# A change to a kernel

A Trainium2 kernel in Tile. Each change is traced through the code before it is run; then its result is given, and at the end why.

## The inputs

From the reference program:

~~~python
D_MODEL = 1024
BATCH = 1
SEQ = 512
DEPTH = 1
HEAD_DIM = 64
MIX_WIDTH = D_MODEL
NSA_HEADS = MIX_WIDTH // 2 // HEAD_DIM
NSA_KV_HEADS = 2
SWA_HEADS = MIX_WIDTH // 2 // HEAD_DIM
SWA_KV_HEADS = 2
CMP_BLOCK = 32
CMP_STRIDE = 16
CMP_HIDDEN = 256
SEL_BLOCK = 64
SEL_TOPK = 16
SEL_Q_CHUNK = 64
NSA_WINDOW = 512
SWA_WINDOW = 128
BAND_BLOCK = 128
N_NSA_BRANCHES = 3
D_FF = 2816
NORM_EPS = 1e-6
NEG_INF = -1e30
FORCE_SCORE = 1e9
ATTN_SCALE = HEAD_DIM ** -0.5
PROJ_SPLITS = (NSA_HEADS * HEAD_DIM, 2 * N_NSA_BRANCHES * NSA_KV_HEADS * HEAD_DIM, N_NSA_BRANCHES * NSA_HEADS, SWA_HEADS * HEAD_DIM, 2 * SWA_KV_HEADS * HEAD_DIM)
PROJ_WIDTH = sum(PROJ_SPLITS)
DEPTH_2 = 2
CHUNK = 64
LEFT_CHUNKS = 8
BAND_CHUNKS = LEFT_CHUNKS + 1
BAND = BAND_CHUNKS * CHUNK
MIX_WIDTH_2 = D_MODEL
RWKV_WIDTH = MIX_WIDTH_2 // 2
ATT_WIDTH = MIX_WIDTH_2 - RWKV_WIDTH
RWKV_HEADS = RWKV_WIDTH // HEAD_DIM
ATT_HEADS = ATT_WIDTH // HEAD_DIM
DECAY_LORA = 64
AAA_LORA = 64
GATE_LORA = 128
def setup_inputs(seed=0):
    out = dict(first_inputs(seed))
    for name, value in second_inputs(seed + 1).items():
        if name != "x":
            out[name + "_2"] = value
    return out
def setup_inputs(seed=0):
    import zlib
    import numpy as np
    out = dict(_drawn_inputs(seed))
    spreads = {}
    factors = {'cmp_k_pos': 3.849,
     'cmp_k_b1': 64.0,
     'cmp_v_b1': 8.0,
     'swa_sinks': 2.908,
     'l0_a0_2': 3.654,
     'l0_k_k_2': 11.519,
     'l0_lnx_b_2': 6.613,
     'l1_pw1_b_2': 7.057,
     'l1_dw_b_2': 3.859,
     'l1_ln_b_2': 7.562,
     'l1_pw2_b_2': 4.779}
    for name, (base, spread) in spreads.items():
        noise = np.random.default_rng([zlib.crc32(name.encode()), seed]).standard_normal(out[name].shape)
        drawn = base * np.exp(spread * noise) if base else spread * noise
        out[name] = jnp.asarray(drawn.astype(out[name].dtype))
    for name, factor in factors.items():
        out[name] = (out[name] * factor).astype(out[name].dtype)
    return out
~~~

## The kernel

This version passes the check below. Parts that the changes do not touch are left out, as marked.

~~~python
from contextlib import ExitStack, contextmanager
import numpy as np
import concourse.bass as bass
import concourse.tile as tile
from concourse import mybir
from concourse._compat import with_exitstack
F32 = mybir.dt.float32
F32R = mybir.dt.float32r
AF = mybir.ActivationFunctionType
ALU = mybir.AluOpType
AX = mybir.AxisListType
PSUM = bass.MemoryType.PSUM
P = 128
T = 512
D = 1024
KT = 8
HD = 64
def f32(ap):
    return ap.bitcast(F32)
class Weights:
    NR, NS, COLS = 3, 3, 1024
    def __init__(self, K, plan):
        self.K, self.plan = K, plan
        self.i = self.loaded = self.split = 0
        self.free = [False] * len(plan)
        p = K.wpool
        self.raw = [p.tile([P, self.COLS], F32, name=f"wraw{i}") for i in range(self.NR)]
# ... lines 28 to 32 left out
    def _load(self):
        j = self.loaded
        self.loaded += 1
        w = self._view(self.raw, j)
        for c0, ap in self.plan[j][3]:
            self.K.nc.sync.dma_start(out=w[:, :, c0:c0 + ap.shape[2]], in_=ap)
    def _split(self):
        j = self.split
        self.split += 1
        w, h, l = (self._view(r, j) for r in (self.raw, self.hi, self.lo))
        self.K.nc.scalar.activation(h, w, AF.Copy)
        self.K.nc.vector.tensor_tensor(l, w, f32(h), op=ALU.subtract)
    def prefetch(self, ahead):
        n = len(self.plan)
        while self.loaded < min(self.split + self.NR, n):
            self._load()
        while self.split < min(self.i + 1 + ahead, n):
            if self.split >= self.NS and not self.free[self.split - self.NS]:
                assert self.split > self.i, "panel still in use"
# ... lines 52 to 55 left out
    def get(self, key, kt, n, parts, ahead=1):
        j = self.i
        assert kt * n <= self.COLS, (key, kt, n)
        assert self.plan[j][:3] == (key, kt, n), (self.plan[j][:3], key, kt, n)
        self.prefetch(ahead)
        self.i += 1
        return self._view(self.hi, j), self._view(self.lo, j), j
    def done(self, j):
        self.free[j] = True
    def busy(self):
        return self.i >= self.NS and not self.free[self.i - self.NS]
class Recorder(Weights):
    def __init__(self):
        self.plan, self.free, self.i = [], [], 0
    def get(self, key, kt, n, parts, ahead=1):
        self.plan.append((key, kt, n, parts))
        self.free.append(False)
        self.i += 1
        return Null(), Null(), self.i - 1
# ... lines 75 to 85 left out
class Dry:
    def __init__(self, K):
        self.K = K
    def __enter__(self):
# ... lines 90 to 96 left out
        K.W = Recorder()
        return K.W
# ... lines 99 to 105 left out
def rows(ap, r0, kt, c0, n):
    return ap[r0:r0 + kt * P, c0:c0 + n].rearrange("(k p) n -> p k n", p=P)
# ... lines 108 to 110 left out
def merge(*items):
    live = [[g, 0.0, tot] for g, tot in items]
    while live:
# ... lines 114 to 118 left out
def chain(*gens):
    for g in gens:
        yield from g
def pipeline(batches, stages):
    n = len(stages)
    for step in range(len(batches) + n - 1):
        live = [stages[s](batches[step - s]) for s in reversed(range(n)) if 0 <= step - s < len(batches)]
        while live:
            for g in list(live):
                try:
                    yield next(g)
                except StopIteration:
                    live.remove(g)
class AttnHelp:
    def split_half(self, dst, src, half):
        nc = self.nc
        a = slice(half * HD, half * HD + HD)
        b = slice(HD - half * HD, P - half * HD)
        nc.scalar.activation(dst[a], src[a], AF.Copy)
        nc.vector.tensor_tensor(dst[b], src[a], f32(dst[a]), op=ALU.subtract)
    def dup_half(self, hh, ll, src, half):
        nc = self.nc
        a = slice(half * HD, half * HD + HD)
        b = slice(HD - half * HD, P - half * HD)
        nc.scalar.activation(hh[a], src[a], AF.Copy)
        nc.scalar.activation(hh[b], src[a], AF.Copy)
        nc.vector.tensor_tensor(ll[a], src[a], f32(hh[a]), op=ALU.subtract)
        nc.vector.tensor_tensor(ll[b], src[a], f32(hh[a]), op=ALU.subtract)
# ... lines 147 to 155 left out
    def pv(self, o, items, pool, width=512):
# ... lines 157 to 159 left out
        for i in range(n + 1):
            cur = None
            if i < n:
# ... lines 163 to 171 left out
                nc.vector.tensor_tensor(tl[:kp, :w], ps[:kp, :w], f32(th[:kp, :w]), op=ALU.subtract)
                cur = (th[:kp, :w], tl[:kp, :w], v, first, last, dst)
                yield 113 * len(parts)
            if prev is not None:
# ... lines 176 to 178 left out
                yield 432
            prev = cur
    def pv_out(self, dst, o, pool):
# ... lines 182 to 184 left out
        lo, hi = slice(0, HD), slice(HD, P)
# ... lines 186 to 189 left out
    def split(self, hi, lo, src):
        self.nc.scalar.activation(hi, src, AF.Copy)
        self.nc.vector.tensor_tensor(lo, src, f32(hi), op=ALU.subtract)
    def values(self, ps, cols, dst, rcol):
        nc = self.nc
        src = ps[:, cols].rearrange("p (a d) -> p a d", d=HD)
        nc.scalar.activation(dst[:, :, 0:HD], src, AF.Copy, scale=rcol)
        nc.vector.scalar_tensor_tensor(dst[:, :, HD:P], src, rcol, f32(dst[:, :, 0:HD]),
                                       op0=ALU.mult, op1=ALU.subtract)
    def gemm_tokens(self, key, w, colsets, width, kstep, evac):
        nc = self.nc
        ps = [self.pool_ps("s"), self.pool_ps("s"), self.pool_ps("t"), self.pool_ps("t")]
        for k0 in range(0, KT, kstep):
            parts, c0 = [], 0
            for c, n in colsets:
                parts.append((c0, rows(w, k0 * P, kstep, c, n)))
                c0 += n
            wh, wl, pid = self.W.get((key, k0), kstep, width, parts)
            for t in range(4):
                s = slice(t * P, (t + 1) * P)
                for k in range(kstep):
                    a, b = self.xh[k0 + k][:, s], self.xl[k0 + k][:, s]
                    o = ps[t][:, :width]
                    nc.tensor.matmul(o, lhsT=a, rhs=wh[:, k, :], start=k0 + k == 0, stop=False)
                    nc.tensor.matmul(o, lhsT=a, rhs=wl[:, k, :], start=False, stop=False)
                    nc.tensor.matmul(o, lhsT=b, rhs=wh[:, k, :], start=False, stop=k0 + k == KT - 1)
                if t == 3:
                    self.W.done(pid)
                yield kstep * 3 * width * 0.42
        for t in range(4):
            evac(t, ps[t])
class Mix1(AttnHelp):
    NSA_Q, CMP, KS, VS, KW, VW, GATE, SWA_Q, SWA_K, SWA_V = (
        0, 512, 768, 896, 1024, 1152, 1280, 1304, 1816, 1944)
    def mix1(self, feed):
        nc, ins = self.nc, self.ins
        w_in, w_out = ins["w_mix_in"], ins["w_mix_out"]
        with self.tc.tile_pool(name="m1", bufs=1) as pool, self.bank_pool("m1", s=2, t=2, o=1):
            self.mp = pool
            self.mix1_consts()
            def proj(name, col, outs, evac):
                return self.gemm([((name, m), KT, [(0, rows(w_in, 0, KT, col + i * P, P))], m)
                                  for i, m in enumerate(outs)], self.xh, self.xl, evac)
            qs, kb, kk, raw = {}, {}, {}, {}
# ... lines 234 to 256 left out
            def evac_raw(m, ps):
                raw[m] = pool.tile([P, T], F32, name=f"raw{m}")
                nc.vector.tensor_tensor(raw[m], ps, self.R, op=ALU.mult)
            def evac_v(t, ps):
                rc = self.Rc[:, t:t + 1]
                self.values(ps, slice(0, 256), V[t][:, 0:4, :], rc)
                self.values(ps, slice(280, 408), V[t][:, 4:6, :], rc)
# ... lines 264 to 268 left out
            def rest():
                yield from proj("raw", self.CMP, range(2), evac_raw)
                yield from proj("ks", self.KS, [0], evac_kk)
                yield from proj("kw", self.KW, [1], evac_kk)
            merge((self.swa(qb, kb, V, ob), 21000), (rest(), 21000))
            drain(proj("qa", self.NSA_Q, range(4), evac_q))
            for i in range(4):
                self.split(self.xh[i], self.xl[i], ob[:, i, :])
            oa = pool.tile([P, 4, T], F32, name="of", bufs=1)
            ah, al = {}, {}
            def split_group(g):
                for i in (2 * g, 2 * g + 1):
                    ah[i] = pool.tile([P, T], F32R, name=f"q{2 * i}")
                    al[i] = pool.tile([P, T], F32R, name=f"q{2 * i + 1}")
                    self.split(ah[i], al[i], oa[:, i, :])
            def out_proj(n, r0, oh, ol, feed=None):
# ... lines 285 to 288 left out
                        feed(m)
                return self.gemm([(("o" + n, m), 4, [(0, rows(w_out, r0, 4, m * P, P))], m) for m in range(KT)],
                                 oh, ol, evac, False)
            merge((chain(self.compress(raw, qs), self.nsa(qs, kk, V, gates, oa, split_group)), 90000),
                  (out_proj("b", 512, self.xh, self.xl), 21000))
            drain(out_proj("a", 0, ah, al, feed))
    def mix1_consts(self):
        nc, pool, ins = self.nc, self.mp, self.ins
        self.qscale = pool.tile([P, 4], F32, name="qscale")
        self.sl8 = pool.tile([P, 8], F32, name="sl8")
        for h in range(8):
            nc.vector.memset(self.qscale[(h % 2) * HD:(h % 2) * HD + HD, h // 2:h // 2 + 1], 2.0 ** (h - 2))
            nc.vector.memset(self.sl8[:, h:h + 1], 2.0 ** -(h + 1))
        self.dist = pool.tile([P, T], F32, name="dist")
        nc.gpsimd.iota(self.dist, pattern=[[1, T]], base=-384, channel_multiplier=-1,
                       allow_small_or_imprecise_dtypes=True)
        nc.gpsimd.affine_select(out=self.dist, in_=self.dist, pattern=[[-1, T]], base=384, channel_multiplier=1,
                                compare_op=ALU.is_ge, fill=-1e34)
        self.distw = pool.tile([P, 256], F32, name="distw")
        nc.gpsimd.affine_select(out=self.distw, in_=self.dist[:, 256:], pattern=[[1, 256]], base=-1,
                                channel_multiplier=-1, compare_op=ALU.is_ge, fill=-1e34)
        self.distc = pool.tile([P, 4, 31], F32, name="distc")
        nc.gpsimd.iota(self.distc, pattern=[[-P, 4], [16, 31]], base=31, channel_multiplier=-1,
                       allow_small_or_imprecise_dtypes=True)
        nc.gpsimd.affine_select(out=self.distc, in_=self.distc, pattern=[[P, 4], [-16, 31]], base=-31,
                                channel_multiplier=1, compare_op=ALU.is_ge, fill=-1e34)
        self.sinks = self.vec_at("sinks")
        self.nsink = pool.tile([P, 8], F32, name="nsink")
        nc.vector.tensor_scalar(self.nsink, self.sinks, -1.0, None, op0=ALU.mult)
        self.cw = {}
        for n in "kv":
            b1 = pool.tile([62, 256], F32, name=f"cb1{n}")
            src = ins[f"cmp_{n}_b1"]
            nc.scalar.dma_start(out=b1, in_=bass.AP(tensor=src.tensor, offset=src.offset, ap=[[0, 62], [1, 256]]))
            w2 = pool.tile([P, 2, HD], F32, name=f"cw2{n}")
            nc.scalar.dma_start(out=w2, in_=rows(ins[f"cmp_{n}_w2"], 0, 2, 0, HD))
            self.cw[n] = (b1, w2)
    def swa(self, qs, kb, V, of):
        nc, pool = self.nc, self.mp
        st = {}
        def s_scores(b):
            g, qt = b
            k0 = max(qt - 1, 0)
            n = (qt - k0 + 1) * P
            nm = pool.tile([P, 4], F32, name="nm", bufs=3)
            l = pool.tile([P, 4], F32, name="l", bufs=3)
            pr = []
            for r in range(4):
                h = 4 * g + r
                p = pool.tile([P, T], F32, name="p", bufs=8)
                ps = self.pool_ps("s")
                ks = slice(k0 * P, k0 * P + n)
                self.scores(ps[:, :n], qs[h][:, qt * P:(qt + 1) * P], kb[g][0][:, ks], kb[g][1][:, ks])
                self.softmax_part(p[:, :n], ps[:, :n], self.distw[:, 256 - n:], -2.0 ** -(h + 1),
                                  self.nsink[:, h:h + 1], nm[:, r:r + 1], l[:, r:r + 1])
                pr.append(p)
                yield 222
            e = pool.tile([P, 4], F32, name="es", bufs=3)
            nc.vector.tensor_tensor(e, nm, self.sinks[:, 4 * g:4 * g + 4], op=ALU.add)
            nc.scalar.activation(e, e, AF.Exp)
            nc.vector.tensor_tensor(l, l, e, op=ALU.add)
            nc.vector.reciprocal(l, l)
            for r in range(4):
                nc.gpsimd.tensor_scalar(pr[r][:, :n], pr[r][:, :n], l[:, r:r + 1], 1.0, op0=ALU.mult, op1=ALU.mult)
            st[b] = (k0, n, pr)
        def s_pv(b):
            g, qt = b
            k0, n, pr = st.pop(b)
            o = self.pool_ps("o")
            nk = n // P
            yield from self.pv(o, [([p[:, i * P:(i + 1) * P] for p in pr], V[k0 + i][:, 4 + g, :], P,
                                    i == 0, i == nk - 1) for i in range(nk)], pool)
            qsl = slice(qt * P, (qt + 1) * P)
            self.pv_out(of[:, 2 * g:2 * g + 2, qsl], o, pool)
        yield from pipeline([(g, qt) for g in range(2) for qt in range(4)], [s_scores, s_pv])
    def compress(self, raw, qs):
        nc, pool, ins = self.nc, self.mp, self.ins
        N = 62
        kc = {}
        for i, n in enumerate("kv"):
            b1, w2 = self.cw[n]
# ... lines 370 to 399 stand in the diff
            yield 0
            pst = self.pool_ps("t")
            uT = pool.tile([P, 2, N], F32, name="cuT", bufs=2)
            for c in range(2):
                nc.tensor.transpose(pst[:, c * N:(c + 1) * N], u[:, c * P:(c + 1) * P], self.ident[:N, :N])
            nc.vector.tensor_copy(uT.rearrange("p a b -> p (a b)"), pst[:, :2 * N])
            yield 200
            ps2 = self.pool_ps("t")
            if n == "k":
                for c in range(2):
                    nc.tensor.matmul(ps2[:HD, :N], lhsT=w2[:, c, :], rhs=uT[:, c, :], start=c == 0, stop=c == 1)
                t = pool.tile([P, N], F32, name="ckt")
                nc.scalar.activation(t[:HD], ps2[:HD, :N], AF.Copy)
                hh = pool.tile([P, N], F32R, name="ckh")
                ll = pool.tile([P, N], F32R, name="ckl")
                self.dup_half(hh, ll, t, 0)
            else:
                vc = pool.tile([31, 2, P], F32R, name="cv")
                for g in range(2):
                    for c in range(2):
                        nc.tensor.matmul(ps2[:31, g * HD:(g + 1) * HD], lhsT=uT[:, c, g * 31:(g + 1) * 31],
                                         rhs=w2[:, c, :], start=c == 0, stop=c == 1)
                src = ps2[:31, :P].rearrange("p (g d) -> p g d", g=2)
                nc.scalar.activation(vc[:, :, 0:HD], src, AF.Copy)
                nc.vector.tensor_tensor(vc[:, :, HD:P], src, f32(vc[:, :, 0:HD]), op=ALU.subtract)
                self.cmp_v = vc
            yield 200
        pc = self.cmp_p = [pool.tile([P, 2, 8, 32], F32, name=f"kbh{i}") for i in range(2)]
        for h in range(8):
            g = h // 4
            ps = self.pool_ps("s")
            cs = slice(g * 31, g * 31 + 31)
            nc.tensor.matmul(ps[:31, :], lhsT=hh[:, cs], rhs=qs[h], start=True, stop=False)
            nc.tensor.matmul(ps[:31, :], lhsT=ll[:, cs], rhs=qs[h], start=False, stop=True)
            t = pool.tile([P, T], F32, name="p", bufs=8)
            nc.scalar.activation(t[:31], ps[:31], AF.Copy)
            pst = self.pool_ps("t")
            for qt in range(4):
                nc.tensor.transpose(pst[:, qt * 32:qt * 32 + 31], t[:31, qt * P:(qt + 1) * P], self.ident[:31, :31])
            pst = pst[:, 0:P].rearrange("p (a b) -> p a b", a=4)
            for i in range(2):
                nc.vector.tensor_tensor(pc[i][:, :, h, 0:31], pst[:, 2 * i:2 * i + 2, 0:31],
                                        self.distc[:, 2 * i:2 * i + 2, :], op=ALU.add)
                nc.vector.tensor_scalar(pc[i][:, :, h, 0:31], pc[i][:, :, h, 0:31], 2.0 ** -(h + 1), None, op0=ALU.mult)
            yield 700
    def cmp_softmax(self, gates):
        nc, pool = self.nc, self.mp
        for qt in range(4):
            p = self.cmp_p[qt // 2][:, qt % 2, :, 0:31]
            m = pool.tile([P, 8], F32, name="cm", bufs=2)
            l = pool.tile([P, 8], F32, name="cl", bufs=2)
            bc = lambda x: x.unsqueeze(2).to_broadcast([P, 8, 31])
            nc.vector.tensor_reduce(m, p, axis=AX.X, op=ALU.max)
            nc.vector.tensor_scalar(m, m, -1e30, None, op0=ALU.max)
            nc.vector.tensor_tensor(p, p, bc(m), op=ALU.subtract)
            nc.scalar.activation(p, p, AF.Exp)
            nc.vector.tensor_reduce(l, p, axis=AX.X, op=ALU.add)
            nc.vector.tensor_scalar(l, l, 1e-30, None, op0=ALU.max)
            nc.vector.reciprocal(l, l)
            nc.vector.tensor_tensor(l, l, gates[:, qt, bass.ds(0, 8, step=3)], op=ALU.mult)
            nc.vector.tensor_tensor(p, p, bc(l), op=ALU.mult)
    def nsa(self, qs, kk, V, gates, of, done):
        nc, pool = self.nc, self.mp
        self.cmp_softmax(gates)
        st = {}
        banks = {}
        def s_scores(b):
            g, qt, brs = b
            n = (qt + 1) * P
            nb = len(brs)
            nm = pool.tile([P, 8], F32, name="nm8", bufs=3)
            l = pool.tile([P, 8], F32, name="l8", bufs=3)
            pr = []
            for r in range(4):
                h = 4 * g + r
                p = pool.tile([P, T], F32, name="p", bufs=8)
                ps = self.pool_ps("s")
                bs = slice(brs[0], brs[-1] + 1)
                self.scores(ps[:, :nb * n].rearrange("p (a b) -> p a b", a=nb), qs[h][:, qt * P:(qt + 1) * P], kk[g][0][:, bs, :n], kk[g][1][:, bs, :n])
                for i in range(nb):
                    s = slice(i * n, (i + 1) * n)
                    c = slice(2 * r + i, 2 * r + i + 1)
                    self.softmax_part(p[:, s], ps[:, s], self.dist[:, T - n:], -2.0 ** -(h + 1), 1e38, nm[:, c], l[:, c])
                pr.append(p)
                yield nb * n * 0.85
            lv = l.rearrange("p (r i) -> p r i", i=2)[:, :, :nb]
            nc.vector.reciprocal(lv, lv)
            for r in range(4):
                for i, br in enumerate(brs):
                    c = (4 * g + r) * 3 + 1 + br
                    s = slice(i * n, (i + 1) * n)
# ... lines 491 to 493 left out
        def s_pv(b):
# ... lines 495 to 511 left out
            yield from self.pv(o, items, pool)
            if last:
                qsl = slice(qt * P, (qt + 1) * P)
                self.pv_out(of[:, 2 * g:2 * g + 2, qsl], o, pool)
                if qt == 3:
                    done(g)
# ... lines 518 to 521 left out
        yield from pipeline(batches, [s_scores, s_pv])
class Mix2(AttnHelp):
    RK, KK, VV, XW, XG, AQ, AK, AV = 0, 512, 1024, 1536, 1664, 1792, 2304, 2816
    DECAY = -0.6065306597126334
    def mix2(self, feed):
        nc, ins, tc = self.nc, self.ins, self.tc
        w_in, w_out = ins["l0_w_in_2"], ins["l0_w_out_2"]
        with (tc.tile_pool(name="dram2", bufs=1, space=bass.MemoryType.DRAM) as dp,
# ... lines 530 to 533 left out
            def proj(name, col, outs, evac):
                return self.gemm([((name, m), KT, [(0, rows(w_in, 0, KT, col + i * P, P))], m)
                                  for i, m in outs], self.xh, self.xl, evac)
            def out_proj(name, r0, kt, oh, ol, feed=None):
# ... lines 538 to 543 left out
                return self.gemm([((name, m), kt, [(0, rows(w_out, r0, kt, m * P, P))], m)
# ... lines 545 to 565 left out
            with (tc.tile_pool(name="core", bufs=1) as cp, tc.tile_pool(name="att2", bufs=1) as ap):
# ... lines 567 to 569 left out
                for i, y in enumerate(ya + yr):
                    self.split(self.xh[i], self.xl[i], y)
                drain(out_proj("oa", 512, 4, self.xh[:4], self.xl[:4]))
                drain(out_proj("or", 0, 4, self.xh[4:], self.xl[4:], feed))
    def mix2_consts(self):
# ... lines 575 to 590 left out
        for b in range(2):
            s = slice(b * HD, b * HD + HD)
# ... lines 593 to 610 left out
    def attention2(self, pool, proj):
# ... lines 612 to 629 left out
        def evac_v(m, ps):
# ... lines 631 to 636 left out
            src = pt.rearrange("p (t h d) -> p t h d", t=4, h=2)
            nc.scalar.activation(v[:, :, :, 0:HD], src, AF.Copy)
            nc.vector.tensor_tensor(v[:, :, :, HD:P], src, f32(v[:, :, :, 0:HD]), op=ALU.subtract)
        for m in range(4):
# ... lines 641 to 645 left out
            for half in range(2):
# ... lines 647 to 663 left out
                for qt in range(4):
                    s = slice(offs[qt], offs[qt] + (qt + 1) * P)
# ... lines 666 to 670 left out
                a = slice(half * HD, half * HD + HD)
                b = slice(HD - half * HD, P - half * HD)
# ... lines 673 to 691 left out
    def half_sigmoid(self, out, src, scale, bias=None):
        nc = self.nc
        nc.scalar.activation(out, src, AF.Tanh, scale=scale, **({} if bias is None else {"bias": bias}))
        nc.vector.tensor_scalar(out, out, 0.5, 0.5, op0=ALU.mult, op1=ALU.add)
    def prep(self, hf, pool, dc):
# ... lines 697 to 783 left out
        half = lambda x: slice(x * HD, x * HD + HD)
# ... lines 785 to 789 left out
        msk = self.mask.rearrange("p a t -> p (a t)").unsqueeze(1).unsqueeze(1).to_broadcast([P, 2, 2, P])
# ... lines 791 to 825 left out
    def solve(self, pool):
# ... lines 827 to 829 left out
        for b in range(2):
            for hf in range(2):
                for p in range(4):
                    for e in range(2):
                        k = b * HD + hf * 32 + p * 8 + e * 4
                        r = e * HD + b * 32
                        src = self.gd[hf][p, r:r + 32].rearrange("s (e h a t) -> s e h a t", e=2, h=4, a=2)
                        nc.sync.dma_start(out=sa[k:k + 4],
                                          in_=src[:, e, :, 0, b * 32:b * 32 + 32].rearrange("s h t -> h s t"))
        nc.vector.memset(sm, 0.0)
        nc.vector.memset(sm.rearrange("p a b -> p (a b)")[:, bass.ds(0, 32, step=33)], 1.0)
        for s in range(31):
# ... lines 842 to 844 left out
            nc.vector.tensor_tensor(tv, sm[:, 0:m, s:s + 1].to_broadcast([P, m, n]),
                                    sa[:, s:s + 1, s + 1:32].to_broadcast([P, m, n]), op=ALU.mult)
            nc.vector.tensor_tensor(sm[:, 0:m, s + 1:32], sm[:, 0:m, s + 1:32], tv, op=ALU.subtract)
# ... lines 848 to 853 left out
    def scan(self, pool, dcs):
        nc = self.nc
        mm = nc.tensor.matmul
        half = lambda x: slice(x * HD, x * HD + HD)
# ... lines 858 to 868 left out
        for p in range(4):
            for hf in range(2):
# ... lines 871 to 891 left out
                for e in range(2):
                    lo = slice(e * HD, e * HD + 32)
                    up = slice(e * HD + 32, e * HD + HD)
# ... lines 895 to 905 left out
                for e in range(2):
                    lo = slice(e * HD, e * HD + 32)
                    up = slice(e * HD + 32, e * HD + HD)
# ... lines 909 to 940 left out
                nc.vector.tensor_tensor(mt, ps[:, 0:256].rearrange("p (a t) -> p a t", a=4),
                                        self.eye2.unsqueeze(1).to_broadcast([P, 4, HD]), op=ALU.add)
                for e in range(2):
                    c = 2 * p + e
                    s_old, s_new = st[c % 2], st[(c + 1) % 2]
                    if c < 7:
# ... lines 947 to 953 left out
                        nc.vector.tensor_tensor(s_new, pz[:, 0:P].rearrange("p (u t) -> p u t", u=2),
                                                dc[:, :, c:c + 1].to_broadcast([P, 2, HD]), op=ALU.mult)
# ... lines 956 to 964 left out
    def post(self, pool, yfs):
# ... lines 966 to 970 left out
        for hf in range(2):
# ... lines 972 to 975 left out
            for u in range(2):
                ps = self.pool_ps("c")
                mm(ps, lhsT=self.bones64, rhs=yf[:, u, :], start=True, stop=True)
                nc.vector.tensor_tensor(yf[:, u, :], yf[:, u, :], ps, op=ALU.subtract)
# ... lines 980 to 1004 left out
class Conv:
# ... lines 1006 to 1009 left out
    SHIFTS, PH, CH = 9, 4, 32
    @contextmanager
    def conv_setup(self):
        nc = self.nc
        with self.tc.tile_pool(name="cw", bufs=1) as pool:
# ... lines 1015 to 1018 left out
            for i in range(self.PH):
                s = slice(i * self.CH, (i + 1) * self.CH)
                nc.vector.tensor_copy(self.eye32[s], self.ident[s, s])
            self.cw = {m: self.conv_weights(m) for m in self.PE_TILES[:2]}
            yield
    def conv_weights(self, m):
        out = []
        shape = [P, self.SHIFTS, self.PH, self.CH]
        for g in range(4):
            w = self.cwp.tile(shape, F32, name="cw", bufs=8)
            self.nc.gpsimd.tensor_tensor(w, self.coef[:, 4 * m + g].unsqueeze(3).to_broadcast(shape),
                                         self.eye32.unsqueeze(1).unsqueeze(1).to_broadcast(shape), op=ALU.mult)
            out.append(w)
        return out
    def conv(self, feed):
        nc, ins = self.nc, self.ins
        w1, w2 = ins["l1_pw1_2"], ins["l1_pw2_2"]
# ... lines 1036 to 1038 left out
        PH, CH, N = self.PH, self.CH, T // self.PH
        blk = lambda i: slice(i * CH, i * CH + CH)
        with self.tc.tile_pool(name="cv", bufs=1) as pool, self.bank_pool("cv", s=2, t=2, o=1):
# ... lines 1042 to 1055 left out
            def pw1(m):
                drain(self.gemm([(("cb", m), KT, [(0, rows(w1, 0, KT, D + m * P, P))], m)], self.xh, self.xl, evac_b))
                drain(self.gemm([(("ca", m), KT, [(0, rows(w1, 0, KT, m * P, P))], m)], self.xh, self.xl, evac_a))
                if m in self.PE_TILES:
                    phases(m)
            X = {}
            def phases(m):
                X[m] = x = pool.tile([P, 4, LAG + N], F32, name="cx", bufs=3)
# ... lines 1064 to 1068 left out
            def products(m):
                W, x = self.cw[m], X[m]
                banks = [self.pool_ps("s")] * 4 if m < KT - 1 else [self.pool_ps("s") for _ in range(2)] * 2
                for g in range(4):
                    ps = banks[g]
                    for s in range(self.SHIFTS):
                        nc.tensor.matmul(ps[:, g * N:(g + 1) * N], lhsT=W[g][:, s].rearrange("p a b -> p (a b)"),
                                         rhs=x[:, g, LAG - s:LAG - s + N], start=s == 0, stop=s == self.SHIFTS - 1)
                y = Y[m].rearrange("p (n s) -> p n s", s=PH)
                for g in range(4):
                    for s in range(PH):
                        src, bias = banks[g][blk(s), g * N:(g + 1) * N], dwb[blk(s), 4 * m + g:4 * m + g + 1]
                        if m == KT - 1 and g % 2:
                            nc.vector.tensor_scalar(y[blk(g), :, s], src, bias, None, op0=ALU.add)
                        else:
                            nc.scalar.activation(y[blk(g), :, s], src, AF.Identity, bias=bias)
            def taps(m):
# ... lines 1086 to 1091 left out
                for j in range(max(nD, nA)):
                    src = u[:, j:j + T]
                    if j == 0:
                        nc.vector.tensor_scalar(acc, src, tap(0), dwb0[:, m:m + 1], op0=ALU.mult, op1=ALU.add)
                    elif j < nD:
                        nc.vector.scalar_tensor_tensor(acc, src, tap(j), acc, op0=ALU.mult, op1=ALU.add)
# ... lines 1098 to 1133 left out
            for m in range(KT):
                y = Y[m]
                nc.vector.tensor_tensor(y, y, self.lnR, op=ALU.mult)
                nc.vector.tensor_tensor(y, y, self.lnD, op=ALU.subtract)
# ... lines 1138 to 1140 left out
                self.split(zh[m], zl[m], y)
            panel = lambda m: (("c2", m), KT, [(0, rows(w2, 0, KT, m * P, P))], m)
            self.gemm_wide([panel(m) for m in range(3)], zh, zl, evac)
            drain(self.gemm([panel(m) for m in range(3, KT)], zh, zl, evac, False))
    def layer_norm(self, pool, Y):
# ... lines 1146 to 1151 left out
        def center(m, first, eng):
            nc.vector.tensor_tensor(Y[m], Y[m], mean, op=ALU.subtract)
# ... lines 1154 to 1158 left out
        while len(seen) < KT:
            m = yield
# ... lines 1161 to 1183 left out
        nc.vector.scalar_tensor_tensor(v, ps[:, 4:8], 1.0 / D, t, op0=ALU.mult, op1=ALU.subtract)
# ... lines 1185 to 1190 left out
        yield
class Kern(Mix1, Mix2, Conv):
# ... lines 1193 to 1202 left out
    def bank_pool(self, name, **bufs):
        assert sum(bufs.values()) <= 5
        with self.tc.tile_pool(name="ps_" + name, bufs=1, space=PSUM) as pool:
            self.banks = (pool, bufs)
            yield
# ... lines 1208 to 1229 left out
        pool, bufs = self.banks
        return pool.tile([P, 512], F32, name="ps_" + tag, tag=tag, bufs=bufs[tag])
    def mm3(self, ps, wh, wl, xh, xl, first, last):
        mm = self.nc.tensor.matmul
        mm(ps, lhsT=wh, rhs=xh, start=first, stop=False)
        mm(ps, lhsT=wh, rhs=xl, start=False, stop=False)
        mm(ps, lhsT=wl, rhs=xh, start=False, stop=last)
    def gemm(self, panels, xh, xl, evac, normed=True):
        for key, kt, parts, m in panels:
            while self.W.busy():
                yield 20
            wh, wl, pid = self.W.get(key, kt, P, parts)
            ps = self.pg()
            for k in range(kt):
                self.mm3(ps, wh[:, k, :], wl[:, k, :], xh[k], xl[k], k == 0, k == kt - 1)
                if k < kt - 1:
                    yield 648
            self.W.done(pid)
# ... lines 1248 to 1251 left out
            yield 648
    def gemm_wide(self, panels, xh, xl, evac):
        W = [self.W.get(key, kt, P, parts, 0) for key, kt, parts, m in panels]
        ps = [self.pg() for _ in panels]
        kt = panels[0][1]
        for k in range(kt):
            for (wh, wl, pid), o in zip(W, ps):
                self.mm3(o, wh[:, k, :], wl[:, k, :], xh[k], xl[k], k == 0, k == kt - 1)
        for (wh, wl, pid), o, p in zip(W, ps, panels):
            self.W.done(pid)
            evac(p[3], o)
    def norm_feed(self, m, g):
        nc, h = self.nc, self.h[m]
        nc.scalar.activation(self.xh[m], h, AF.Copy, scale=g[:, m:m + 1])
        nc.vector.scalar_tensor_tensor(self.xl[m], h, g[:, m:m + 1], f32(self.xh[m]), op0=ALU.mult, op1=ALU.subtract)
# ... lines 1267 to 1322 left out
    def spread_ps(self, ps, cols):
        nc = self.nc
        for t in range(4):
            nc.tensor.matmul(ps[:, t * P:(t + 1) * P], lhsT=cols[:, t:t + 1].to_broadcast([P, P]), rhs=self.ident,
# ... lines 1327 to 1348 left out
    def ffn(self, name, kind, w_in, w_out, chunks, pool, feed, scale):
# ... lines 1350 to 1352 left out
        def up(c):
# ... lines 1354 to 1373 left out
            def store(m, ut):
                ah, al = A[m - t0]
                nc.scalar.activation(ah, ut, AF.Copy)
                nc.vector.tensor_tensor(al, ut, f32(ah), op=ALU.subtract)
            def panel(k, off, j):
                return ((name, k, j), KT, [(0, rows(w_in, 0, KT, off + j * P, P))], j)
            for j in range(t0, t0 + n):
                if kind == "swiglu":
                    yield from self.gemm([panel("g", 0, j)], self.xh, self.xl, evac_gate)
                    yield from self.gemm([panel("u", F, j)], self.xh, self.xl, evac_up)
                else:
                    yield from self.gemm([panel("u", 0, j)], self.xh, self.xl, evac_sq)
        def down(c):
# ... lines 1387 to 1394 left out
            yield from self.gemm([((name, "d", c, m), n, [(0, rows(w_out, t0 * P, n, m * P, P))], m)
                                  for m in range(KT)],
                                 [a[0] for a in A], [a[1] for a in A], evac, False)
        for c in range(len(chunks)):
            yield from up(c)
            if c:
                yield from down(c - 1)
        yield from down(len(chunks) - 1)
# ... lines 1403 to 1454 left out
    def run(self):
        with Dry(self) as rec:
            self.network()
        self.W = Weights(self, rec.plan)
        self.network()
        assert self.W.i == len(rec.plan)
# ... lines 1461 to 1465 left out
def lay_out(inputs):
# ... lines 1467 to 1471 left out
    for name, src in (("ffn1_norm", "ffn1_norm"), ("mix_norm", "mix_norm"), ("ffn2_norm", "ffn2_norm"),
# ... lines 1473 to 1478 left out
        add(name, a[src].reshape(-1, P).T)
# ... lines 1480 to 1505 left out
def kernel(**inputs):
# ... lines 1507 to 1510 left out
    ins = {k: nc.dram_tensor("in_" + k, v.shape, mybir.dt.from_np(v.dtype), kind="ExternalInput").ap()
           for k, v in arrays.items()}
    ins["out"] = nc.dram_tensor("out_0", (T, D), F32, kind="ExternalOutput").ap()
# ... lines 1514 to 1517 left out
~~~

## The check

Each version is built for the chip and then run in the instruction-level simulator with its race detector on. The run must end, and the outputs must be finite and agree with the reference within bounds. A version can fail by a data race, a semaphore race, a deadlock, NaN or inf, wrong values, a read of memory that it has not written, or a refusal by the build. The simulator fills memory that was never written with NaN and refuses most reads of bytes that still belong to an earlier tile. Tile gives a tile its slot at its first write; tiles of one tag take their slots in the order in which the code first writes them, while other ready work may be reordered; a deadlock over slots is found when the kernel is built.

## Change 1, to the kernel above

~~~diff
--- before.py
+++ after.py
@@ -370,30 +370,33 @@
             pos = self.vec_at(f"pos_{n}")
             w1 = ins[f"cmp_{n}_w1"]
             ps1 = self.pool_ps("s")
-            for j in range(16):
-                f = pool.tile([P, N], F32, name="cf", bufs=3)
+            slot = lambda name, dt: pool.tile([P, T], dt, name=name, tag="p", bufs=8)[:, 0:8 * N].rearrange(
+                "p (j c) -> p j c", j=8)
+            for late in range(2):
+                f, h_, l_ = slot("cf", F32), slot("cfh", F32R), slot("cfl", F32R)
                 for g in range(2):
                     a = slice(g * HD, g * HD + HD)
+                    blocks = raw[i][a].rearrange("p (b j e) -> p j b e", b=32, e=2)
                     for par in range(2):
-                        src = raw[i][a, bass.ds(2 * j + par, 31, step=16)]
-                        nc.vector.tensor_scalar(f[par * HD:par * HD + HD, g * 31:(g + 1) * 31], src,
-                                                pos[a, 16 * par + j:16 * par + j + 1], None, op0=ALU.add)
-                h_ = pool.tile([P, N], F32R, name="cfh", bufs=3)
-                l_ = pool.tile([P, N], F32R, name="cfl", bufs=3)
-                nc.vector.tensor_copy(h_, f)
-                nc.vector.tensor_tensor(l_, f, f32(h_), op=ALU.subtract)
-                if j % 4 == 0:
-                    while self.W.busy():
-                        yield 20
-                    wh, wl, pid = self.W.get(("c" + n, j), 4, 256, [(0, rows(w1, j * P, 4, 0, 256))])
-                k = j % 4
-                o = ps1[:N, :256]
-                nc.tensor.matmul(o, lhsT=h_, rhs=wh[:, k, :], start=j == 0, stop=False)
-                nc.tensor.matmul(o, lhsT=h_, rhs=wl[:, k, :], start=False, stop=False)
-                nc.tensor.matmul(o, lhsT=l_, rhs=wh[:, k, :], start=False, stop=j == 15)
-                if k == 3:
-                    self.W.done(pid)
-                yield 333
+                        j0 = 16 * par + 8 * late
+                        nc.vector.tensor_tensor(
+                            f[par * HD:par * HD + HD, :, g * 31:g * 31 + 31], blocks[:, :, late:late + 31, par],
+                            pos[a, j0:j0 + 8].unsqueeze(2).to_broadcast([HD, 8, 31]), op=ALU.add)
+                self.split(h_, l_, f)
+                for j in range(8):
+                    jj = 8 * late + j
+                    if jj % 4 == 0:
+                        while self.W.busy():
+                            yield 20
+                        wh, wl, pid = self.W.get(("c" + n, jj), 4, 256, [(0, rows(w1, jj * P, 4, 0, 256))])
+                    k = jj % 4
+                    o = ps1[:N, :256]
+                    nc.tensor.matmul(o, lhsT=h_[:, j], rhs=wh[:, k, :], start=jj == 0, stop=False)
+                    nc.tensor.matmul(o, lhsT=h_[:, j], rhs=wl[:, k, :], start=False, stop=False)
+                    nc.tensor.matmul(o, lhsT=l_[:, j], rhs=wh[:, k, :], start=False, stop=jj == 15)
+                    if k == 3:
+                        self.W.done(pid)
+                    yield 333
             u = pool.tile([62, 256], F32, name="cu", bufs=2)
             nc.vector.tensor_tensor(u, ps1[:N, :256], b1, op=ALU.add)
             nc.scalar.activation(u, u, AF.Gelu_apprx_tanh)
~~~

### Trace

1. Inventory of the single hunk, in order.
   - Tiles `cf`, `cfh`, `cfl` ([P, 62], 3 buffers each) go. A lambda `slot` takes a [P, 512] tile from tag `"p"` (8 buffers) and views columns 0:496 as [P, 8, 62].
   - The 16-trip `j` loop becomes `late` in 0..1 with an inner `j` of 8 and `jj = 8 * late + j`.
   - The add with `pos` becomes one `tensor_tensor` over [64, 8, 31] in place of eight `tensor_scalar` calls of [64, 31].
   - The rounding copy moves from VectorE to ScalarE through `self.split`.
   - Weight panel keys, matmul flags and yields are rewritten in terms of `jj`.

2. View shape. `8 * N` is 8 × 62 = 496, at most 512, and `"p (j c) -> p j c", j=8` gives c = 62. The last byte used is 496 × 4 = 1984 of 2048. F32 and F32R are both 4 bytes, and the other printed `"p"` tiles are also [P, 512] F32, so the slot size does not grow. If `name="p"` supplies the tag, the existing eight slots are shared. Printed reuse of that sort exists: `name=f"q{2 * i}"` with `bufs` unstated. Three tags of small tiles are dropped, so space shrinks.

3. Is the same token read? Old source: `bass.ds(2 * j + par, 31, step=16)`, that is 16c + 2j + par for c in 0..30. New: `"p (b j e) -> p j b e", b=32, e=2` splits 512 as 32 × 8 × 2, so token = 16b + 2j + e.
   - `late`=0, j=0, par=0: b 0..30 gives 0, 16, ..., 480. Old jj=0 gives the same.
   - `late`=0, j=5, par=1: 11, 27, ..., 491. Old: 2·5+1 = 11 start, the same.
   - `late`=1, j=7, par=1: b 1..31 gives 16+14+1 = 31 up to 496+15 = 511. Old jj=15: start 31, last 31+480 = 511.
   
   The slice `late:late + 31` ends at 32 at most, within b = 32. The mapping is exact.

4. Is the same position column added? Old: `16 * par + j`. New: `j0 = 16 * par + 8 * late`, then j0..j0+7. For par=1, late=1 this is 24..31, with column 31 at j=7; the old index for j=15 was 31. `unsqueeze(2).to_broadcast([HD, 8, 31])` spreads [64, 8] along the block dimension, matching `blocks[:, :, late:late + 31, par]`, which is [64, 8, 31].

5. Operand legality of the new add. Both inputs are in SBUF and start at partition g·64. The Trainium skill's VectorE page warns about two SBUF tensor inputs in different quadrants; here both start in quadrant 0 (g=0) or quadrant 2 (g=1), so the hang condition is not met. The output starts at par·64, which may differ from the inputs; that can hold the instruction but does not make it the dangerous kind. Free dimensions are (2, 8),(16, 31) for the source, (1, 8),(0, 31) for `pos` and (62, 8),(1, 31) for the output: two each, within a 3-D pattern. Later dimensions stay inside a partition, since 511 is the largest source element.

6. Is every byte of `f` written before `self.split` reads it? The four calls cover partitions 0:64 and 64:128 (par) and, for every j, columns 0:31 and 31:62 (g). Their union is 128 × 8 × 62, all 496 columns. Columns 496:512 are never written, but `f`, `h_` and `l_` all exclude them. `h_` is fully written by `activation(hi, src, AF.Copy)` before the subtraction reads `f32(hi)`; `l_` is fully written by that subtraction. No NaN-filled byte reaches a matmul.

7. The rounding. Formerly `tensor_copy` produced F32R `h_`; now ScalarE does. `split` uses the same ScalarE Copy into F32R for `xh[i]`, and `l_` is the difference from whatever was stored, so hi + lo stays consistent. The matmul operand `h_[:, j]` is [128, 62] F32R with unit step against `wh[:, k, :]` of [128, 256], output `ps1[:62, :256]`. That is 1 KiB in one bank.

8. Accumulation and panels. `jj` runs 0..15; `start=jj == 0` is the first matmul, `stop=jj == 15` the last. Panels are requested at jj = 0, 4, 8, 12 with rows `jj * P`, and released at k = 3. jj=8 begins `late`=1 with j=0, so `wh` from panel 4 is not reused past jj=7. There is still one `yield 333` per jj and the `busy()` loop sits before each `get`, so the interleaving under `merge` and the panel order recorded by `Recorder` match the former ones.

9. Could the `"p"` ring deadlock? Three slots per `late`, two `late` per n, two n: twelve first writes over eight slots, in the order f, h_, l_. Count from slot 0, as if the slots were taken in turn.
   - k: late 0 takes 0,1,2; late 1 takes 3,4,5.
   - v: late 0 takes 6,7 and then `l_` takes 0 again, the k late-0 `f`, whose last readers are the k `split` pair, already earlier.
   - v late 1: `f`, `h_`, `l_` take slots that are free by then, for instance 1, 2, 3, released after the k late-0 matmuls (1, 2) and the k late-1 `split` (3).
   
   Each wait points to work that precedes it and needs no later `"p"` tile. The actual slots depend on `swa` and on which slots are free at each first write.

10. Can neighbours hold slots? `swa` finishes under the earlier `merge`, and its `pr` tiles are last read in `s_pv`. `nsa` follows `compress` in `chain`, so its score tiles come after. The concurrent `out_proj("b", ...)` uses `xh`, `xl` and panels; its evacuation is left out. The k matmuls wait on panels whose release depends on that gemm, and that gemm on panels that the compress matmuls release, but nothing printed makes that gemm take a `"p"` slot of its own, and each of these waits points to work that precedes it. After the loops, `t = pool.tile([P, T], F32, name="p", bufs=8)` reuses slots of finished `"p"` tiles.

11. Removed waits. Reuse of the old `cf*` buffers was ordered by Tile, and the new tiles are likewise tracked through their views, as `pst = pst[:, 0:P].rearrange(...)` already has its tile reached through a view. ScalarE's read of `f` and VectorE's read of `h_` are tracked dependencies, for which Tile generates the semaphores. In the dry run the objects are stand-ins whose body is left out; the new calls (`rearrange`, `unsqueeze`, `to_broadcast`, indexing) are of kinds already used in `uT.rearrange` and `bc`.

12. Weighing. No fault was found in indices, coverage, accumulation or slot order. The riskiest new access is twelve tiles cycling through tag `"p"`; it closes because `self.split(h_, l_, f)` consumes `f` at once and the `jj` loop consumes `h_` and `l_` before the next `late` needs a recycled slot. Next is the view `blocks[:, :, late:late + 31, par]`, closed by the arithmetic in step 3. The forecast is a pass, with small residual doubt over the unseen stand-in class and `pv` tags.

Verdict before the run: it passes the check (chance of passing: 90 in 100).

### Result

The version passed the check.

## Why change 1 passed

A near version was refused by the build:

~~~text
ValueError: Not enough space for pool "m1" with 117.9375 kb per partition, max_allocated=0 in MemoryType.SB. There was 110.4375 kb per partition left
  Pool allocated at kernel.py:227
  line 1518, in kernel: tile_net(tc, ins, where, arrays["vec"].shape[1])
~~~

From that version to this one:

~~~diff
--- before.py
+++ after.py
@@ -370,32 +370,32 @@
             pos = self.vec_at(f"pos_{n}")
             w1 = ins[f"cmp_{n}_w1"]
-            f = pool.tile([P, 16, N], F32, name="cf")
-            for g in range(2):
-                a = slice(g * HD, g * HD + HD)
-                blocks = raw[i][a].rearrange("p (b j e) -> p j b e", b=32, e=2)
-                for par in range(2):
-                    for late in range(2):
-                        js = slice(8 * late, 8 * late + 8)
+            ps1 = self.pool_ps("s")
+            slot = lambda name, dt: pool.tile([P, T], dt, name=name, tag="p", bufs=8)[:, 0:8 * N].rearrange(
+                "p (j c) -> p j c", j=8)
+            for late in range(2):
+                f, h_, l_ = slot("cf", F32), slot("cfh", F32R), slot("cfl", F32R)
+                for g in range(2):
+                    a = slice(g * HD, g * HD + HD)
+                    blocks = raw[i][a].rearrange("p (b j e) -> p j b e", b=32, e=2)
+                    for par in range(2):
+                        j0 = 16 * par + 8 * late
                         nc.vector.tensor_tensor(
-                            f[par * HD:par * HD + HD, js, g * 31:g * 31 + 31], blocks[:, :, late:late + 31, par],
-                            pos[a, 16 * par + js.start:16 * par + js.stop].unsqueeze(2).to_broadcast([HD, 8, 31]),
-                            op=ALU.add)
-            h_ = pool.tile([P, 16, N], F32R, name="cfh")
-            l_ = pool.tile([P, 16, N], F32R, name="cfl")
-            self.split(h_, l_, f)
-            ps1 = self.pool_ps("s")
-            for j in range(16):
-                if j % 4 == 0:
-                    while self.W.busy():
-                        yield 20
-                    wh, wl, pid = self.W.get(("c" + n, j), 4, 256, [(0, rows(w1, j * P, 4, 0, 256))])
-                k = j % 4
-                o = ps1[:N, :256]
-                nc.tensor.matmul(o, lhsT=h_[:, j], rhs=wh[:, k, :], start=j == 0, stop=False)
-                nc.tensor.matmul(o, lhsT=h_[:, j], rhs=wl[:, k, :], start=False, stop=False)
-                nc.tensor.matmul(o, lhsT=l_[:, j], rhs=wh[:, k, :], start=False, stop=j == 15)
-                if k == 3:
-                    self.W.done(pid)
-                yield 333
+                            f[par * HD:par * HD + HD, :, g * 31:g * 31 + 31], blocks[:, :, late:late + 31, par],
+                            pos[a, j0:j0 + 8].unsqueeze(2).to_broadcast([HD, 8, 31]), op=ALU.add)
+                self.split(h_, l_, f)
+                for j in range(8):
+                    jj = 8 * late + j
+                    if jj % 4 == 0:
+                        while self.W.busy():
+                            yield 20
+                        wh, wl, pid = self.W.get(("c" + n, jj), 4, 256, [(0, rows(w1, jj * P, 4, 0, 256))])
+                    k = jj % 4
+                    o = ps1[:N, :256]
+                    nc.tensor.matmul(o, lhsT=h_[:, j], rhs=wh[:, k, :], start=jj == 0, stop=False)
+                    nc.tensor.matmul(o, lhsT=h_[:, j], rhs=wl[:, k, :], start=False, stop=False)
+                    nc.tensor.matmul(o, lhsT=l_[:, j], rhs=wh[:, k, :], start=False, stop=jj == 15)
+                    if k == 3:
+                        self.W.done(pid)
+                    yield 333
             u = pool.tile([62, 256], F32, name="cu", bufs=2)
             nc.vector.tensor_tensor(u, ps1[:N, :256], b1, op=ALU.add)
~~~

The easiest break is SBUF space. The near version gave the hoisted block three tiles of its own, `f = pool.tile([P, 16, N], F32, name="cf")` and the matching `cfh` and `cfl`. Each takes 16 × 62 × 4 = 3968 bytes per partition, so the three take 11.625 KiB. The message asks 117.9375 KiB for pool "m1" with 110.4375 left, which is 7.5 KiB too much.

The passing version halves the block with `for late in range(2)` and takes each half through `tag="p", bufs=8`. Such a tile is [P, 512] F32 or F32R, 2048 bytes, the size the other `"p"` tiles already have. The 496 columns in use need 1984. Tiles of one tag share `bufs` slots, so no space is added. Subtracting 11.625 gives 106.3125 KiB, about 4.125 below the limit; this is arithmetic, and no run prints it.

The deciding rule is the build's per-partition limit, from the message. Sharing a ring is safe because each half needs three of the eight slots, `self.split(h_, l_, f)` finishes with `f`, and the half's eight `jj` trips finish with `h_` and `l_`. A recycled slot therefore waits only on earlier work. The indexing keeps the old tokens: 16b + 2j + e, with `late:late + 31` ending at 32.

On a chip. No chip run of this version is shown, and a pass in the simulator leaves that open.

The trace in hindsight. The forecast was right. Step 2 decided it: the view's 1984 of 2048 bytes fits an existing `"p"` slot, so the pool does not grow. Step 9 showed the twelve first writes reusing slots only behind earlier work. One reason in step 5 is wrong: by the Trainium skill's VectorE page, an instruction is held when its output's start quadrant differs from that of the last output to the same memory, not from that of its own inputs. Step 5 took `pos` to be in SBUF, step 10 the evacuation of `out_proj`, and step 12 the `pv` tags and the stand-in class, all from left-out lines. The pass settles the doubts about `pv` tags and the stand-in as far as the build and simulator go. The trace formed no pool total, so it did not see how near the limit separate tiles would come.

To carry over. When small per-trip tiles are replaced by one batched block, multiply out the bytes of each new tile at its `bufs`. If the block borrows an existing tag, check that it fits that tag's slot and that every recycled slot waits only on work issued earlier.
